# A change to a kernel

A Trainium2 kernel in Tile. Each change is traced through the code before it is run; then its result is given, and at the end why.

## The inputs

From the reference program:

~~~python
D_MODEL = 1024
BATCH = 1
SEQ = 512
DEPTH = 2
GRID_W = 64
D_GROUP = 256
N_GROUPS = 4
D_MIX = N_GROUPS * D_GROUP
HEAD_DIM = 64
CONV_A_WIDTH = 31
CONV_B_WIDTH = 3
SWA_Q_HEADS = D_GROUP // HEAD_DIM
SWA_KV_HEADS = 2
SWA_WINDOW = 128
SWA_BLOCK = 128
NA_HEADS = D_GROUP // HEAD_DIM
NA_KH_MAX = 8
NA_KW = 16
ROPE_THETA = 10000.0
EPS = 1e-6
NEG_INF = -1e30
SPLIT_SIZES = (
    D_GROUP, D_GROUP, D_GROUP,
    D_GROUP, D_GROUP, D_GROUP, D_GROUP,
    SWA_Q_HEADS * HEAD_DIM, SWA_KV_HEADS * HEAD_DIM,
    SWA_KV_HEADS * HEAD_DIM, D_GROUP,
    NA_HEADS * HEAD_DIM, NA_HEADS * HEAD_DIM,
    NA_HEADS * HEAD_DIM, D_GROUP,
)
D_IN = sum(SPLIT_SIZES)
POOL_GROUPS = 4
POOL_GROUP_DIM = D_MODEL // 16
POOL_WIDTH = POOL_GROUPS * POOL_GROUP_DIM
POOL_WINDOWS = (2, 4, 8, 16)
MLA_HEADS = 8
MLA_NOPE_DIM = D_MODEL // 16
MLA_ROPE_DIM = D_MODEL // 32
MLA_V_DIM = D_MODEL // 16
MLA_Q_RANK = 3 * D_MODEL // 8
MLA_KV_RANK = D_MODEL // 4
Q_BLOCK = 128
LRU_HEADS = 4
def setup_inputs(seed=0):
    out = dict(first_inputs(seed))
    for name, value in second_inputs(seed + 1).items():
        if name != "x":
            out[name + "_2"] = value
    return out
def setup_inputs(seed=0):
    import zlib
    import numpy as np
    out = dict(_drawn_inputs(seed))
    spreads = {}
    factors = {'conv_a_b': 4.096,
     'ln_a_g': 3.239,
     'ln_a_b': 8.0,
     'swa_sink': 8.0,
     'na_rpb': 8.0,
     'g_q_2': 8.0,
     'g_kv_2': 6.788,
     'b_lru_a_2': 48.336,
     'b_lru_x_2': 23.309,
     'b_gate_2': 8.0}
    for name, (base, spread) in spreads.items():
        noise = np.random.default_rng([zlib.crc32(name.encode()), seed]).standard_normal(out[name].shape)
        drawn = base * np.exp(spread * noise) if base else spread * noise
        out[name] = __import__('jax').numpy.asarray(drawn.astype(out[name].dtype))
    for name, factor in factors.items():
        out[name] = (out[name] * factor).astype(out[name].dtype)
    return out
~~~

## The kernel

This version passes the check below. Parts that the changes do not touch are left out, as marked.

~~~python
from contextlib import ExitStack
import numpy as np
import concourse.bass as bass
import concourse.tile as tile
from concourse import mybir
from concourse._compat import with_exitstack
F32 = mybir.dt.float32
F32R = mybir.dt.float32r
I32 = mybir.dt.int32
AF = mybir.ActivationFunctionType
ALU = mybir.AluOpType
PSUM = bass.MemoryType.PSUM
P = 128
S = 512
D = 1024
KD = D // P
DEPTH = 2
EPS = 1e-6
NEG = -1e30
FLOOR = -3.0e38
CH = 1024
WORK = 8
PROBS = 2
RAW, WBUF = 2, 3
FIRST = (14, 15)
AU, AV, AZ, BB, BC, BX, BZ, CQ, CK, CV, CZ, DQ, DK, DV, DZ = 0, 2, 4, 6, 8, 10, 12, 14, 16, 17, 18, 20, 22, 24, 26
SWA_ORDER = (0, 2, 1, 3)
_VECS = [
    ("norm_g", DEPTH, D), ("conv_a_b", DEPTH, 256), ("ln_a_g", DEPTH, 256), ("ln_a_b", DEPTH, 256),
    ("final_norm_g", 1, D), ("g_mix_2", DEPTH, D), ("pool_scale_2", DEPTH, 256), ("g_q_2", DEPTH, 384),
    ("g_kv_2", DEPTH, 256), ("conv_b_2", DEPTH, 256), ("b_lru_a_2", DEPTH, 256), ("b_lru_x_2", DEPTH, 256),
    ("lru_lambda_2", DEPTH, 256), ("b_gate_2", DEPTH, 3072), ("g_ffn_2", DEPTH, D),
]
_CONVS = [("conv_a_w", DEPTH, 31), ("conv_b_w", DEPTH, 3), ("conv_w_2", DEPTH, 4)]
HEADED = ("w_pool_grp_2", "w_lru_a_2", "w_lru_x_2")
VCOL = {}
_n = 0
for _name, _l, _w in _VECS:
    VCOL[_name] = (_n, _w // P)
    _n += _l * _w // P
for _name, _l, _w in _CONVS:
    VCOL[_name] = (_n, 2 * _w)
    _n += _l * 2 * _w
NVEC = _n
@with_exitstack
def two_blocks(ctx: ExitStack, tc: tile.TileContext, g: dict):
    nc = tc.nc
    V, A, G, T = nc.vector, nc.scalar, nc.gpsimd, nc.tensor
    cst = ctx.enter_context(tc.tile_pool(name="cst", bufs=1))
    wp = ctx.enter_context(tc.tile_pool(name="wp", bufs=1))
    ap_ = ctx.enter_context(tc.tile_pool(name="act", bufs=1))
    ps = ctx.enter_context(tc.tile_pool(name="ps", bufs=1, space=PSUM))
    cnt = [0]
    def uniq(n):
        cnt[0] += 1
        return f"{n}_{cnt[0]}"
    def work(n="w", shape=(P, S), dt=F32):
        return ap_.tile(list(shape), dt, tag="work", name=uniq(n), bufs=WORK)
    def gate(n="g", shape=(P, S), dt=F32):
        return ap_.tile(list(shape), dt, tag="gate", name=uniq(n), bufs=16)
    def hl(n="hl", dt=F32R):
        return ap_.tile([P, S], dt, tag="hl", name=uniq(n), bufs=32)
    def small(n="s", dt=F32):
        return ap_.tile([P, 8], dt, tag="small", name=uniq(n), bufs=24)
    def mmps(n="mm"):
        return ps.tile([P, S], F32, tag="mm", name=uniq(n), bufs=3)
    def auxps(n="aux"):
        return ps.tile([P, S], F32, tag="t", name=uniq(n), bufs=2)
    def scps(n="sc"):
        return ps.tile([P, S], F32, tag="sc", name=uniq(n), bufs=2)
    def tps(n="t"):
        return ps.tile([P, S], F32, tag="t", name=uniq(n), bufs=2)
    def ops(n="o"):
        return ps.tile([P, S], F32, tag="o", name=uniq(n), bufs=1)
    x = [ap_.tile([P, S], F32, tag=f"x{k}", name=f"x{k}", bufs=1) for k in range(KD)]
    vec = cst.tile([P, NVEC], F32, name="vec")
    nc.sync.dma_start(out=vec, in_=g["vec"])
    nc.sync.dma_start(out=x[0], in_=g["xT"][0:P, :])
    def col(name, l, c):
        o, w = VCOL[name]
        o += l * w + c
        return vec[:, o : o + 1]
    def const(name, shape):
        t = cst.tile(list(shape), F32, name="c_" + name)
        nc.sync.dma_start(out=t, in_=g[name])
        return t
    ones = cst.tile([P, 1], F32, name="ones")
    G.memset(ones, 1.0)
    ones_r = cst.tile([P, P], F32R, name="ones_r")
    A.activation(ones_r, ones.to_broadcast([P, P]), AF.Copy)
    def split(src, hi, lo, scale=None, n=None):
        if scale is None:
            A.activation(hi, src, AF.Copy)
            V.tensor_tensor(lo, src, hi.bitcast(F32), op=ALU.subtract)
        else:
            A.activation(hi, src, AF.Copy, scale=scale)
            V.scalar_tensor_tensor(lo, src, scale, hi.bitcast(F32), op0=ALU.mult, op1=ALU.subtract)
    def split_tile(src, scale=None, n="h"):
        hi, lo = hl(n + "h"), hl(n + "l")
        split(src, hi, lo, scale)
        return hi, lo
    def weights(dram, kk, m):
        n = kk * m
        raw = wp.tile([P, CH], F32, tag="raw", name=uniq("raw"), bufs=RAW)
        nc.sync.dma_start(out=raw[:, :n], in_=dram)
        hi = wp.tile([P, CH], F32R, tag="whi", name=uniq("whi"), bufs=WBUF)
        lo = wp.tile([P, CH], F32R, tag="wlo", name=uniq("wlo"), bufs=WBUF)
        split(raw[:, :n], hi[:, :n], lo[:, :n])
        h = hi[:, :n].rearrange("p (k m) -> p k m", k=kk)
        l = lo[:, :n].rearrange("p (k m) -> p k m", k=kk)
        return h, l
    def mm3(out, terms, first=True, last=True):
        n = len(terms)
        for i, ((wh, wl), (xh, xl)) in enumerate(terms):
            T.matmul(out, lhsT=wh, rhs=xh, start=(first and i == 0), stop=False)
            T.matmul(out, lhsT=wh, rhs=xl, start=False, stop=False)
            T.matmul(out, lhsT=wl, rhs=xh, start=False, stop=(last and i == n - 1))
    def gemm(dram, xs, order=None):
        kk = len(xs)
        h, l = weights(dram, kk, P)
        out = mmps()
        mm3(out, [((h[:, k, :], l[:, k, :]), xs[k]) for k in order or range(kk)])
        return out
    def ahead(drams, xs, banks):
        outs = [bank() for bank in banks]
        ws = [weights(d, KD, P) for d in drams[:2]]
        for ks in (range(KD - 1), range(KD - 1, KD)):
            for out, (h, lo) in zip(outs, ws):
                for k in ks:
                    mm3(out, [((h[:, k, :], lo[:, k, :]), xs[k])], k == 0, k == KD - 1)
        h, lo = weights(drams[2], KD, P)
        mm3(outs[2], [((h[:, k, :], lo[:, k, :]), xs[k]) for k in range(KD)])
        return outs
    def token_sums(parts):
        p = auxps("ss")
        for b in range(4):
            for i, t in enumerate(parts):
                T.matmul(p[:, b : b + 1], lhsT=t[:, b * P : (b + 1) * P], rhs=ones,
                         start=(i == 0), stop=(i == len(parts) - 1))
        return p[:, :4]
    def mean_eps(ss, n):
        v = small("v")[:, : ss.shape[1]]
        V.tensor_scalar(v, ss, 1.0 / n, EPS, op0=ALU.mult, op1=ALU.add)
        return v
    def rsqrt(v):
        y, t = small("y")[:, : v.shape[1]], small("t")[:, : v.shape[1]]
        V.tensor_scalar(y.bitcast(I32), v.bitcast(I32), 1, None, op0=ALU.arith_shift_right)
        V.tensor_scalar(y.bitcast(I32), y.bitcast(I32), -1.0, float(0x5F3759DF), op0=ALU.mult, op1=ALU.add)
        for _ in range(3):
            V.tensor_tensor(t, y, y, op=ALU.mult)
            V.scalar_tensor_tensor(t, t, -0.5, v, op0=ALU.mult, op1=ALU.mult)
            V.scalar_tensor_tensor(y, t, 1.5, y, op0=ALU.add, op1=ALU.mult)
        return y
    def spread(y, n="rstd"):
        yh, yl = small("yh", dt=F32R)[:, :4], small("yl", dt=F32R)[:, :4]
        V.tensor_copy(yh, y)
        V.tensor_tensor(yl, y, yh.bitcast(F32), op=ALU.subtract)
        p = auxps("sp")
        dh, dl = work("dh", dt=F32R), work("dl", dt=F32R)
        for b in range(4):
            V.tensor_scalar(dh[:, b * P : (b + 1) * P], ident, yh[:, b : b + 1].bitcast(F32), None, op0=ALU.mult)
        for b in range(4):
            V.tensor_scalar(dl[:, b * P : (b + 1) * P], ident, yl[:, b : b + 1].bitcast(F32), None, op0=ALU.mult)
        T.matmul(p, lhsT=ones_r, rhs=dh, start=True, stop=False)
        T.matmul(p, lhsT=ones_r, rhs=dl, start=False, stop=True)
        r = ap_.tile([P, S], F32, tag="rstd", name=uniq(n), bufs=3)
        A.activation(r, p, AF.Copy)
        return r
    def rstd_of(parts, n):
        return spread(rsqrt(mean_eps(token_sums(parts), n)))
    class SumSq:
        def __init__(self, eng=G):
            self.acc, self.last, self.eng = None, None, eng
        def add(self, src, scale=1.0):
            sq = work("sq")[:, : src.shape[1]]
            A.activation(sq, src, AF.Square, scale=scale)
            if self.last is not None:
                if self.acc is None:
                    self.acc = self.last
                else:
                    new = work("sqa")[:, : src.shape[1]]
                    self.eng.tensor_tensor(new, self.acc, self.last, op=ALU.add)
                    self.acc = new
            self.last = sq
        def parts(self):
            if self.acc is None:
                return [self.last]
            new = work("sqa")[:, : self.last.shape[1]]
            V.tensor_tensor(new, self.acc, self.last, op=ALU.add)
            return [new]
    def transpose_into(out, in_):
        T.matmul(out, lhsT=in_, rhs=ident, is_transpose=True, start=True, stop=True)
    def rope(t, cos, sin, out, copy):
        rot = work("rot")
        for r in range(4):
            copy(rot[32 * r : 32 * r + 32], t[32 * (r ^ 1) : 32 * (r ^ 1) + 32])
        V.tensor_tensor(rot, rot, sin, op=ALU.mult)
        V.tensor_tensor(out, t, cos, op=ALU.mult)
        V.tensor_tensor(out, out, rot, op=ALU.add)
    def acopy(out, in_):
        A.activation(out, in_, AF.Copy)
    class Probs:
        def __init__(self, keys):
            self.keys = keys
            self.off = [0]
            for b0, b1 in keys:
                self.off.append(self.off[-1] + (b1 - b0) * P)
        def rows(self, i):
            return self.p[:, self.off[i] : self.off[i + 1]]
        def block(self, i, b):
            o = self.off[i] + (b - self.keys[i][0]) * P
            return self.p[:, o : o + P]
        def softmax(self, score, mask_of, scale, sinks=None, norm=A):
            self.p = ap_.tile([P, 10 * P], F32, tag="prob", name=uniq("p"), bufs=PROBS)
            m, sm = small("m")[:, :4], small("sm")[:, :4]
            for i, (b0, b1) in enumerate(self.keys):
                sc = scps()
                n = (b1 - b0) * P
                score(sc[:, :n], i, b0, b1)
                V.tensor_tensor_reduce(out=self.rows(i), in0=sc[:, :n], in1=mask_of(i), scale=1.0, scalar=FLOOR,
                                       op0=ALU.add, op1=ALU.max, accum_out=m[:, i : i + 1])
                if i == 1:
                    yield
            nm = small("nm")[:, :4]
            if sinks is None:
                V.tensor_scalar(nm, m, -scale, None, op0=ALU.mult)
            else:
                V.tensor_scalar(nm, m, -scale, sinks[1], op0=ALU.mult, op1=ALU.min)
            yield
            for i in range(4):
                A.activation(self.rows(i), self.rows(i), AF.Exp, bias=nm[:, i : i + 1], scale=scale,
                             accum_out=sm[:, i : i + 1])
            if sinks is not None:
                es = small("es")[:, :4]
                A.activation(es, nm, AF.Exp, bias=sinks[0])
# ... lines 236 to 238 left out
            for i in range(4):
                if norm is A:
                    A.activation(self.rows(i), self.rows(i), AF.Copy, scale=rs[:, i : i + 1])
                else:
                    V.tensor_scalar(self.rows(i), self.rows(i), rs[:, i : i + 1], None, op0=ALU.mult)
            yield
    def pv_pair(heads, out):
        keys = heads[0][0].keys
        blocks = [(i, b) for i, (b0, b1) in enumerate(keys) for b in range(b0, b1)]
        for u in range(0, len(blocks), 2):
            pt = tps()
            at = {}
            for j, (pr, _) in enumerate(heads):
                for e, (i, b) in enumerate(blocks[u : u + 2]):
                    at[j, e] = slice((2 * j + e) * P, (2 * j + e + 1) * P)
                    transpose_into(pt[:, at[j, e]], pr.block(i, b))
            t = ap_.tile([P, S], F32, tag="pth", name=uniq("pt"), bufs=4)
            A.activation(t, pt, AF.Copy)
            for e, (i, b) in enumerate(blocks[u : u + 2]):
                for j, (_, v) in enumerate(heads):
# ... lines 259 to 262 left out
    def gated(z_ps, R):
        z = work("z")
        V.tensor_tensor(z, z_ps, R, op=ALU.mult)
        t = work("tz")
        A.activation(t, z, AF.Tanh, scale=0.5)
        zz = work("zz")
        V.scalar_tensor_tensor(zz, t, 1.0, z, op0=ALU.add, op1=ALU.mult)
        return zz
    def scaled(p, R, n="e", alloc=work):
        t = alloc(n)
        V.tensor_tensor(t, p, R, op=ALU.mult)
        return t
    first_w, first, xs = {}, {}, []
    for k in range(KD):
        if k:
            nc.sync.dma_start(out=x[k], in_=g["xT"][k * P : (k + 1) * P, :])
        if k < len(FIRST):
            first_w[FIRST[k]] = weights(g["w_in"][0, FIRST[k]], KD, P)
            first[FIRST[k]] = mmps()
        xs.append(split_tile(x[k], col("norm_g", 0, k), "x"))
    for j in range(KD + len(FIRST) - 1):
        for i, c in enumerate(FIRST):
            k = j - i
            if 0 <= k < KD:
                h, lo = first_w[c]
                mm3(first[c], [((h[:, k, :], lo[:, k, :]), xs[k])], k == 0, k == KD - 1)
    ident = const("ident", (P, P))
    sq = SumSq(V)
    for k in range(KD):
        sq.add(x[k])
    hvec = cst.tile([P, NVEC], F32, name="hvec")
    V.tensor_scalar(hvec, vec, 0.5, None, op0=ALU.mult)
    def hcol(name, l, c):
        o, w = VCOL[name]
        o += l * w + c
        return hvec[:, o : o + 1]
    R = rstd_of(sq.parts(), D)
    class Side:
        def __init__(self, pieces):
            self.pieces, self.got = dict(pieces), {}
            self.order = [n for n, _ in pieces]
        def __getitem__(self, name):
            if name not in self.got:
                self.got[name] = self.pieces[name]()
            return self.got[name]
        def beside(self, main, steps, taps=(), per=0):
            taps = iter(taps)
            done = 0
            for n, _ in enumerate(main):
                while done < len(self.order) and done * steps <= n * len(self.order):
                    self[self.order[done]]
                    done += 1
                for _ in range(per):
                    next(taps, lambda: None)()
            for name in self.order:
                self[name]
    for l in range(DEPTH):
        def proj(c):
            return first.pop(c) if c in first else gemm(g["w_in"][l, c], xs)
        y = [None] * 8
        def finish_y(c, src):
            y[c] = split_tile(src, None, "y")
        def values(t, alloc, n):
            tp = tps()
            for b in range(4):
                transpose_into(tp[:, b * P : (b + 1) * P], t[:, b * P : (b + 1) * P])
            v = alloc(n)
            A.activation(v, tp, AF.Copy)
            return v
        def queries(t, alloc, n):
            out = []
            for j in range(2):
                q = alloc(n)
                a, b = slice(64 * j, 64 * j + 64), slice(64 - 64 * j, 128 - 64 * j)
                split(t[a], q[a], q[b])
                out.append(q)
            return out
        def keys(t, alloc, n):
            out = []
            for j in range(2):
                h, lo = alloc(n), alloc(n)
                a, b = slice(64 * j, 64 * j + 64), slice(64 - 64 * j, 128 - 64 * j)
                A.activation(h[a], t[a], AF.Copy)
                A.activation(h[b], t[a], AF.Copy)
                V.tensor_tensor(lo[a], t[a], h[a].bitcast(F32), op=ALU.subtract)
                V.tensor_tensor(lo[b], t[a], h[a].bitcast(F32), op=ALU.subtract)
                out.append((h, lo))
            return out
        def band(i):
            return max(i - 1, 0), min(i + 2, 4)
        band_keys = [band(i) for i in range(4)]
        def scores(q, k, j):
            def f(out, i, b0, b1):
                for part in range(2):
                    T.matmul(out, lhsT=q[j][:, i * P : (i + 1) * P], rhs=k[j][part][:, b0 * P : b1 * P],
                             start=(part == 0), stop=(part == 1))
            return f
        def swa_m(i):
            b0, b1 = band(i)
            return swa_mask[:, (b0 - i + 1) * P : (b1 - i + 1) * P]
        def g32(n):
            return gate(n, dt=F32R)
        ts = [scaled(proj(CQ + c), R, "cq") for c in range(2)]
# ... lines 366 to 368 left out
        if l == 0:
            swa_mask = const("swa_mask", (P, 3 * P))
            sink = cst.tile([P, 2 * 4], F32, name="sink")
            nc.sync.dma_start(out=sink, in_=g["sink"].to_broadcast([P, 8]))
            nsink = cst.tile([P, 2 * 4], F32, name="nsink")
# ... lines 374 to 385 left out
        def tap(acc, pad, c, k):
            V.scalar_tensor_tensor(acc, pad[:, k : k + S], hcol("conv_a_w", l, c * 31 + k), acc,
                                   op0=ALU.mult, op1=ALU.add)
        for c in range(2):
# ... lines 390 to 393 left out
            pad = ap_.tile([P, S + 64], F32, tag="pad", name=uniq("pad"), bufs=3)
# ... lines 395 to 397 left out
            acc = ap_.tile([P, S], F32, tag="hc", name=uniq("hc"), bufs=2)
# ... lines 399 to 416 left out
        def scaled_tiles(p, n):
            t = work(n)
            V.tensor_tensor(t.rearrange("p (j r c) -> p r j c", j=4, r=8), p.rearrange("p (r j c) -> p r j c", j=4, r=8),
                            R.rearrange("p (r j c) -> p r j c", j=4, r=8), op=ALU.mult)
            return t
# ... lines 422 to 436 left out
        def biases(c):
            out = []
            for h in (2 * c, 2 * c + 1):
                mid, ends = gate("bmid"), gate("bends")
                nc.sync.dma_start(out=mid[:, :384], in_=g["rpb"][l, h, :, :384])
                nc.sync.dma_start(out=ends, in_=g["rpb"][l, h, :, 384:])
                out.append((mid, ends))
            return out
        def scaled_keys(c):
            t = scaled_tiles(proj(DK + c), "dkr")
            A.activation(t, t, AF.Copy, scale=0.125)
            return keys(t, g32, "dk")
        def conv_b(c):
            xb = scaled(proj(BX + c), R, "bx")
            cb = scaled(proj(BC + c), R, "bc")
            pad = ap_.tile([P, S + 64], F32, tag="pad", name=uniq("padb"), bufs=3)
            G.memset(pad[:, :1], 0.0)
            G.memset(pad[:, S + 1 : S + 2], 0.0)
            V.tensor_tensor(pad[:, 1 : S + 1], cb, xb, op=ALU.mult)
            return pad
        def gate_b(c):
            pad = side["xb", c]
            acc = work("convb")
            V.tensor_scalar(acc, pad[:, 0:S], col("conv_b_w", l, c * 3), None, op0=ALU.mult)
            for k in range(1, 3):
                V.scalar_tensor_tensor(acc, pad[:, k : k + S], col("conv_b_w", l, c * 3 + k), acc,
                                       op0=ALU.mult, op1=ALU.add)
            bg = scaled(proj(BB + c), R, "bb")
            V.tensor_tensor(bg, acc, bg, op=ALU.mult)
            return bg
        def finish_b(c):
            zz = gated(proj(BZ + c), R)
            V.tensor_tensor(zz, side["hb", c], zz, op=ALU.mult)
            finish_y(2 + c, zz)
# ... lines 471 to 487 left out
        def finish_a(c):
            side["ln", 0]
            zz = gated(proj(AZ + c), R)
            V.tensor_tensor(zz, hc[c], zz, op=ALU.mult)
            finish_y(c, zz)
# ... lines 493 to 505 left out
        def attention():
            yield from swa(side)
            yield from na(side)
        side.beside(attention(), 52, taps, 2)
        sq = SumSq()
        last = l == DEPTH - 1
# ... lines 512 to 525 left out
        first = dict(zip(cs, ahead([g["w_in_2"][0, c] if last else g["w_in"][l + 1, c] for c in cs], xs, (scps, scps, ops))))
        v1 = mean_eps(token_sums(sq.parts()), D)
        if not last:
            R = spread(rsqrt(v1))
        else:
# ... lines 531 to 533 left out
            R = spread(rsqrt(v2))
# ... lines 535 to 541 left out
    sp4 = cst.tile([P, nl], F32, name="sp4")
    t0, t1, t2, t3 = (cst.tile([P, nl], F32, name=f"spt{i}") for i in range(4))
    A.activation(t0, lam, AF.Abs)
    A.activation(t0, t0, AF.Exp, scale=-1.0)
    V.tensor_scalar(t1, t0, 2.0, None, op0=ALU.add)
    V.reciprocal(t1, t1)
    V.tensor_tensor(t1, t0, t1, op=ALU.mult)
    V.tensor_tensor(t2, t1, t1, op=ALU.mult)
    V.memset(t3, 1.0 / 19)
    for k in range(17, 0, -2):
        V.tensor_tensor(t3, t3, t2, op=ALU.mult)
        V.tensor_scalar(t3, t3, 1.0 / k, None, op0=ALU.add)
    V.tensor_tensor(t3, t3, t1, op=ALU.mult)
    V.tensor_scalar(t0, lam, -1.0, 0.0, op0=ALU.mult, op1=ALU.max)
    V.scalar_tensor_tensor(sp4, t3, 2.0, t0, op0=ALU.mult, op1=ALU.add)
    V.tensor_scalar(sp4, sp4, 4.0, None, op0=ALU.mult)
    invc = cst.tile([P, 2, 16], F32, name="invc")
    nc.sync.dma_start(out=invc, in_=g["invc"])
    for l in range(DEPTH):
        bdt = cst.tile([P, 6, P], F32, tag="bd", name=uniq("bd"), bufs=1)
        nc.sync.dma_start(out=bdt, in_=g["bd"][l])
        bd = {(n, c): bdt[:, 2 * i + c, :] for i, n in enumerate(HEADED) for c in range(2)}
        def proj(c):
            return first.pop(c) if c in first else gemm(g["w_in_2"][l, c], xs)
        cos, sin = gate("cos"), gate("sin")
        nc.sync.dma_start(out=cos, in_=g["cos32"])
        nc.sync.dma_start(out=sin, in_=g["sin32"])
        kl, sqk = [], SumSq()
        for c in range(2):
            t = scaled(proj(5 + c), R, "kl")
            sqk.add(t)
            kl.append(t)
        Rk = rstd_of(sqk.parts(), 256)
        ql, sqq = [], SumSq()
        for c in range(3):
            t = scaled(proj(2 + c), R, "ql")
            sqq.add(t)
            ql.append(split_tile(t, col("g_q_2", l, c), "q"))
        Rq = rstd_of(sqq.parts(), 384)
        ckv = []
        for c in range(2):
            V.tensor_tensor(kl[c], kl[c], Rk, op=ALU.mult)
            ckv.append(split_tile(kl[c], col("g_kv_2", l, c), "c"))
        kr = scaled(proj(7), R, "kr")
        krr = work("krr")
        rope(kr, cos, sin, krr, acopy)
        v = [ap_.tile([P, S], F32, tag="hc", name=uniq("v"), bufs=2) if tt < 2 else hl("v", F32) for tt in range(4)]
        def values():
            vh, vl = weights(g["w_v"][l], 2, S)
            for tt in range(4):
                ts = slice(tt * P, (tt + 1) * P)
                p = mmps("vps")
                mm3(p, [((ckv[k][0][:, ts], ckv[k][1][:, ts]), (vh[:, k, :], vl[:, k, :])) for k in range(2)])
                A.activation(v[tt], p, AF.Copy)
        q, kt, qr = {}, {}, {}
        def qk(c):
            for j in range(2):
                q[2 * c + j], kt[2 * c + j] = gate("q"), gate("k")
            if c % 2 == 0:
                t = scaled(gemm(g["w_q"][l, 4 + c // 2], ql), Rq, "qr")
                qr[c // 2] = work("qrr")
                rope(t, cos, sin, qr[c // 2], acopy)
            for j in range(2):
                V.tensor_copy(q[2 * c + j][64:], qr[c // 2][64 * (c % 2) : 64 * (c % 2) + 64])
            p = gemm(g["w_q"][l, c], ql)
            for j in range(2):
                V.tensor_tensor(q[2 * c + j][0:64], p[64 * j : 64 * j + 64], Rq[64 * j : 64 * j + 64], op=ALU.mult)
            p = gemm(g["w_k"][l, c], ckv)
            for j in range(2):
                A.activation(kt[2 * c + j][0:64], p[64 * j : 64 * j + 64], AF.Copy)
                A.activation(kt[2 * c + j][64:], krr[64 * j : 64 * j + 64], AF.Copy)
        yo = []
        def mla(c):
            heads = []
            for h in (2 * c, 2 * c + 1):
                def score(out, i, b0, b1):
                    T.matmul(out, lhsT=q[h][:, i * P : (i + 1) * P], rhs=kt[h][:, b0 * P : b1 * P], start=True, stop=True)
                pr = Probs([(0, i + 1) for i in range(4)])
                yield from pr.softmax(score, lambda i: mla_mask[:, (3 - i) * P :], 96 ** -0.5, norm=V)
                heads.append((pr, lambda b, h=h: v[b][:, 64 * h : 64 * h + 64]))
            o = ops()
            yield from pv_pair(heads, o)
            ot = work("ot")
            A.activation(ot, o, AF.Copy)
            yo.append(split_tile(ot, None, "o"))
        ypool = {}
        def pool(c):
            pu = ap_.tile([P, S + 64], F32, tag="pad", name=uniq("padp"), bufs=3)
# ... lines 630 to 633 left out
            w = 1
            wins = (2, 4) if c == 0 else (8, 16)
            while w < wins[1]:
                nxt = ap_.tile([P, S + 64], F32, tag="pad", name=uniq("padd"), bufs=3)
# ... lines 638 to 641 left out
                for j in range(2):
                    if w == wins[j]:
# ... lines 644 to 646 left out
                        V.tensor_scalar(mixed[r0 : r0 + 64, 16:], cur[r0 : r0 + 64, 32 : S + 16], 1.0 / w, None,
                                        op0=ALU.mult)
            V.tensor_tensor(mixed, mixed, pu[:, 16 : S + 16], op=ALU.subtract)
            p = auxps("pool")
            T.matmul(p, lhsT=bd["w_pool_grp_2", c], rhs=mixed, start=True, stop=True)
            t = work("yp")
            A.activation(t, p, AF.Copy, scale=col("pool_scale_2", l, c))
            ypool[c] = split_tile(t, None, "yp")
        ylru, lru = {}, {}
        def lru_in(c):
            pu = ap_.tile([P, S + 64], F32, tag="pad", name=uniq("padl"), bufs=3)
            G.memset(pu[:, :3], 0.0)
            V.tensor_tensor(pu[:, 3 : S + 3], proj(8 + c), R, op=ALU.mult)
            u = work("u")
            V.tensor_scalar(u, pu[:, 0:S], col("conv_w_2", l, c * 4), col("conv_b_2", l, c), op0=ALU.mult, op1=ALU.add)
            for k in range(1, 4):
                V.scalar_tensor_tensor(u, pu[:, k : k + S], col("conv_w_2", l, c * 4 + k), u, op0=ALU.mult, op1=ALU.add)
            p = auxps("ga")
            T.matmul(p, lhsT=bd["w_lru_a_2", c], rhs=u, start=True, stop=True)
            tr = work("tr")
            A.activation(tr, p, AF.Tanh, bias=hcol("b_lru_a_2", l, c), scale=0.5)
            p = auxps("gx")
            T.matmul(p, lhsT=bd["w_lru_x_2", c], rhs=u, start=True, stop=True)
            ti = work("ti")
            A.activation(ti, p, AF.Tanh, bias=hcol("b_lru_x_2", l, c), scale=0.5)
            V.scalar_tensor_tensor(ti, ti, 1.0, u, op0=ALU.add, op1=ALU.mult)
            V.tensor_scalar(tr, tr, 1.0, sp4[:, 2 * l + c : 2 * l + c + 1], op0=ALU.add, op1=ALU.mult)
            a = work("a")
            A.activation(a, tr, AF.Exp, scale=-1.0)
            A.activation(tr, tr, AF.Tanh)
            a2 = ap_.tile([P, S + 64], F32, tag="pad", name=uniq("a2"), bufs=3)[:, :S]
            A.activation(a2, a, AF.Square)
            V.scalar_tensor_tensor(a2, a2, 1.0, tr, op0=ALU.add, op1=ALU.mult)
            lru[c] = (a, a2, ti)
        def lru_scan():
            for c in range(2):
                a2 = lru[c][1]
                A.activation(a2, a2, AF.Sqrt, scale=0.25)
            for c in range(2):
                a, a2, ti = lru[c]
                V.tensor_tensor(ti, ti, a2, op=ALU.mult)
                V.tensor_tensor_scan(a2, a, ti, 0.0, op0=ALU.mult, op1=ALU.add)
                ylru[c] = split_tile(a2, None, "yl")
        tg1 = {}
        def gate_of(i, m, alloc):
            lg = scaled(proj(10 + 8 * i + m), R, "lg")
            t = alloc("tg")
            A.activation(t, lg, AF.Tanh, bias=hcol("b_gate_2", l, 8 * i + m), scale=0.5)
            return t
        def early_gate(m):
            tg1[m] = gate_of(1, m, gate)
        pieces = [(("pool", c), lambda c=c: pool(c)) for c in range(2)] + [(("lru", c), lambda c=c: lru_in(c)) for c in range(2)]
        pieces += [(("scan", 0), lru_scan)]
        pieces += [(("gate", m), lambda m=m: early_gate(m)) for m in range(KD)]
        side = Side(pieces)
        def heads():
            for c in range(4):
                for i, _ in enumerate(mla(c)):
                    yield
                    if i == 4 and c < 2:
                        qk(c + 2)
                        yield
        side["pool", 0]
        values()
        qk(0)
        side["pool", 1]
        qk(1)
        side.beside(heads(), 42)
        mg = []
        for m in range(KD):
            tg = {0: gate_of(0, m, work), 2: gate_of(2, m, work), 1: tg1[m]}
            h, lo = weights(g["w_br"][l, m], 8, P)
            acc = None
            for i, k0, ops_ in ((0, 0, ypool), (2, 6, ylru), (1, 2, yo)):
                p = mmps("br")
                mm3(p, [((h[:, k0 + k, :], lo[:, k0 + k, :]), ops_[k]) for k in range(len(ops_))])
                t = work("mgt")
                V.scalar_tensor_tensor(t, tg[i], 1.0, p, op0=ALU.add, op1=ALU.mult)
                if acc is None:
                    acc = t
                else:
                    V.tensor_tensor(acc, acc, t, op=ALU.add)
            hi, lo = gate("mh", dt=F32R), gate("ml", dt=F32R)
            split(acc, hi, lo)
            mg.append((hi, lo))
        sq = SumSq()
        hs = []
        for m in range(KD):
            p = gemm(g["w_out_2"][l, m], mg)
            V.scalar_tensor_tensor(x[m], p, 0.5, x[m], op0=ALU.mult, op1=ALU.add)
            sq.add(x[m])
            hs.append(split_tile(x[m], col("g_ffn_2", l, m), "h"))
        sums = sq
        sq = SumSq()
        nxs = []
        last = l == DEPTH - 1
        for qt in range(4):
            f = []
            for c in range(8):
                p = gemm(g["w_ff1_2"][l, 8 * qt + c], hs)
                t = work("relu")
                A.activation(t, p, AF.Relu)
                V.tensor_tensor(t, t, t, op=ALU.mult)
                hi, lo = gate("fh", dt=F32R), gate("fl", dt=F32R)
                split(t, hi, lo)
                f.append((hi, lo))
                if qt == 0 and c == 1:
                    rf = rsqrt(mean_eps(token_sums(sums.parts()), D))
                    V.tensor_tensor(rf, rf, rf, op=ALU.mult)
                    Rf2 = spread(rf)
            if last and qt == 3:
                break
            for m in range(KD):
                p = gemm(g["w_ff2_2"][l, qt, m], f)
                t = work("ff")
                V.tensor_tensor(t, p, Rf2, op=ALU.mult)
                V.tensor_tensor(x[m], x[m], t, op=ALU.add)
                if qt == 3:
                    sq.add(x[m])
                    nxs.append(split_tile(x[m], col("g_mix_2", l + 1, m), "x"))
        if not last:
            xs = nxs
            first = dict(zip((5, 6, 2), ahead([g["w_in_2"][l + 1, c] for c in (5, 6, 2)], xs, (scps, scps, ops))))
            R = rstd_of(sq.parts(), D)
    gf = []
    for h in range(2):
        t = ap_.tile([P, S + 64], F32, tag="pad", name=uniq("gf"), bufs=3)[:, :S]
        nc.sync.dma_start(out=t, in_=g["g_final"][:, h * S : (h + 1) * S].to_broadcast([P, S]))
        gf.append(t)
    ss = small("ssh")
    first_half = []
    for h in range(2):
        ws = []
        for k in range(0, KD, 2):
            raw = wp.tile([P, CH], F32, tag="raw", name=uniq("raw"), bufs=RAW)
            nc.sync.dma_start(out=raw.rearrange("p (j m) -> p j m", j=2), in_=g["w_last"][:, h, k : k + 2])
            ws += [split_tile(raw[:, S * i : S * i + S], None, "wf") for i in range(2)]
        for b in range(4):
            ts = slice(b * P, (b + 1) * P)
            tp = scps()
            for j in range(4):
                transpose_into(tp[:, j * P : (j + 1) * P], x[4 * h + j][:, ts])
            xt = work("xt")
            A.activation(xt, tp, AF.Copy)
            p = mmps("last")
            mm3(p, [((f[k][0][:, ts], f[k][1][:, ts]), ws[k]) for k in range(KD)])
            if h == 0 and b % 2 == 0:
                pair = ap_.tile([P, 10 * P], F32, tag="prob", name=uniq("yh"), bufs=PROBS)
            yh = pair[:, S * (b % 2) : S * (b % 2) + S] if h == 0 else xt
            V.scalar_tensor_tensor(yh, p, rf[:, b : b + 1], xt, op0=ALU.mult, op1=ALU.add)
            sq = work("sq")
            A.activation(sq, yh, AF.Square, accum_out=ss[:, 4 * h + b : 4 * h + b + 1])
            (V, G)[h].tensor_tensor(yh, yh, gf[h], op=ALU.mult)
            if h == 0:
                first_half.append(yh)
                continue
            v = small("v")[:, :1]
            V.tensor_tensor(v, ss[:, b : b + 1], ss[:, 4 + b : 5 + b], op=ALU.add)
            r = rsqrt(mean_eps(v, D))
            o0 = first_half[b]
            V.tensor_scalar(yh, yh, r, None, op0=ALU.mult)
            A.activation(o0, o0, AF.Copy, scale=r)
            nc.sync.dma_start(out=g["out"][ts, S:], in_=yh)
            nc.sync.dma_start(out=g["out"][ts, :S], in_=o0)
def _tiled(w, cols=None):
    n, k, e = w.shape
    return w.reshape(n, k // P, P, e // P, P).transpose(0, 3, 2, 1, 4)
def _rope_tables(half):
    pos = np.arange(S, dtype=np.float32)
    d = 2 * half
    inv = (10000.0 ** (-np.arange(0, d, 2, dtype=np.float32).astype(np.float64) / d)).astype(np.float32)
    ang = (pos[:, None] * inv[None, :]).astype(np.float32).astype(np.float64)
    c, s = np.cos(ang).astype(np.float32).T, np.sin(ang).astype(np.float32).T
    sign = np.where(np.arange(P) // 32 % 2 == 0, -1.0, 1.0).astype(np.float32)[:, None]
    return np.tile(c, (P // half, 1)), np.tile(s, (P // half, 1)) * sign
def _constants():
# ... lines 823 to 835 left out
def _pack(a):
    cols = []
    for name, l, w in _VECS:
        cols.append(a[name].reshape(l * w // P, P).T)
    for name, l, w in _CONVS:
        cols.append(a[name].reshape(l, w, 2, P).transpose(3, 0, 2, 1).reshape(P, l * 2 * w))
    return np.concatenate(cols, axis=1)
def _layout(a):
    d = {"xT": a["x"][0].T, "vec": _pack(a)}
    heads = [64 * h + i for h in SWA_ORDER for i in range(64)]
    cols = np.arange(3584)
    cols[1792:2048] = 1792 + np.array(heads)
    cols[2304:2560] = 2304 + np.array(heads)
    d["w_in"] = _tiled(a["w_in"][:, :, cols])
    rows = np.arange(D)
    rows[512:768] = 512 + np.array(heads)
    d["w_out"] = _tiled(a["w_out"][:, rows, :])
    d["sink"] = a["swa_sink"].reshape(1, 8)
    pad = np.concatenate([a["na_rpb"], np.full((DEPTH, 4, 15, 1), NEG, np.float32)], axis=3)
    qr, qc = np.arange(P)[:, None] // 16, np.arange(P)[:, None] % 16
    rows, cols = [], []
    for j, tiles in ((1, (0, 1, 2)), (0, (0, 1)), (3, (2, 3))):
        key = np.concatenate([np.arange(P) + P * t for t in tiles])[None, :]
        kr, kc = key % P // 16, 16 * (key // P) + key % 16
        c0 = np.clip(16 * j + qc - 8, 0, 48)
        ok = (kc >= c0) & (kc < c0 + 16)
        rows.append(np.broadcast_to(kr - qr + 7, ok.shape))
        cols.append(np.where(ok, np.clip(kc - 16 * j - qc, -15, 15) + 15, 31))
    d["rpb"] = pad[:, :, np.concatenate(rows, axis=1), np.concatenate(cols, axis=1)]
    w = a["w_in_2"]
    k1, k2 = w[..., 896:912], w[..., 912:928]
    z = np.zeros_like(k1)
    d["w_in_2"] = _tiled(np.concatenate([w[..., :896], k1, z, k2, z, z, k1, z, k2, w[..., 928:]], axis=2))
    wq = a["w_q_up_2"].reshape(DEPTH, 384, 8, 96)
    d["w_q"] = _tiled(np.concatenate([wq[..., :64].reshape(DEPTH, 384, 512), wq[..., 64:].reshape(DEPTH, 384, 4, 2, 2, 16).transpose(0, 1, 2, 4, 3, 5).reshape(DEPTH, 384, 256)], axis=2))
    wk = a["w_kv_up_2"].reshape(DEPTH, 256, 8, 128)
    d["w_k"] = _tiled(wk[..., :64].reshape(DEPTH, 256, 512))
    d["w_v"] = wk[..., 64:].reshape(DEPTH, 2, P, 512).transpose(0, 2, 1, 3)
    d["w_br"] = _tiled(np.concatenate([a["w_pool_proj_2"], a["w_mla_o_2"], a["w_lru_proj_2"]], axis=1))
    d["w_out_2"] = _tiled(a["w_out_2"])
    d["w_ff1_2"] = _tiled(a["w_ff1_2"])
    d["w_ff2_2"] = a["w_ff2_2"].reshape(DEPTH, 4, 8, P, 8, P).transpose(0, 1, 4, 3, 2, 5)
    d["w_last"] = a["w_ff2_2"][-1, 3 * D :].reshape(KD, P, 2, S).transpose(1, 2, 0, 3)
    d["g_final"] = a["g_final_2"].reshape(1, D)
    bd = np.zeros((DEPTH, P, 6, P), np.float32)
    for i, n in enumerate(HEADED):
        for h in range(4):
            r = slice(64 * (h % 2), 64 * (h % 2) + 64)
            bd[:, r, 2 * i + h // 2, r] = a[n][:, h]
    d["bd"] = bd
    d.update(_constants())
    return {n: np.ascontiguousarray(v) for n, v in d.items()}
def kernel(**inputs):
    import concourse.bacc as bacc
    from concourse.bass_utils import run_bass_kernel_spmd
    arrays = _layout({n: np.asarray(v) for n, v in inputs.items()})
    nc = bacc.Bacc("TRN2", target_bir_lowering=False, num_devices=1)
    g = {}
    for n, v in arrays.items():
        g[n] = nc.dram_tensor("in_" + n, v.shape, mybir.dt.from_np(v.dtype), kind="ExternalInput").ap()
    g["out"] = nc.dram_tensor("out", (S, D), F32, kind="ExternalOutput").ap()
    with tile.TileContext(nc) as tc:
        two_blocks(tc, g)
    r = run_bass_kernel_spmd(nc, [{"in_" + n: v for n, v in arrays.items()}], core_ids=[0])
    return r.results[0]["out"][None]
~~~

## The check

Each version is built for the chip and then run in the instruction-level simulator with its race detector on. The run must end, and the outputs must be finite and agree with the reference within bounds. A version can fail by a data race, a semaphore race, a deadlock, NaN or inf, wrong values, a read of memory that it has not written, or a refusal by the build. The simulator fills memory that was never written with NaN and refuses most reads of bytes that still belong to an earlier tile. Tile gives a tile its slot at its first write; tiles of one tag take their slots in the order in which the code first writes them, while other ready work may be reordered; a deadlock over slots is found when the kernel is built.

## Change 1, to the kernel above

~~~diff
--- before.py
+++ after.py
@@ -12,6 +12,7 @@
 PSUM = bass.MemoryType.PSUM
 P = 128
 S = 512
+HS = S // 2
 D = 1024
 KD = D // P
 DEPTH = 2
@@ -21,7 +22,7 @@
 CH = 1024
 WORK = 8
 PROBS = 2
-RAW, WBUF = 2, 3
+RAW, WBUF = 4, 4
 FIRST = (14, 15)
 AU, AV, AZ, BB, BC, BX, BZ, CQ, CK, CV, CZ, DQ, DK, DV, DZ = 0, 2, 4, 6, 8, 10, 12, 14, 16, 17, 18, 20, 22, 24, 26
 SWA_ORDER = (0, 2, 1, 3)
@@ -121,6 +122,78 @@
         out = mmps()
         mm3(out, [((h[:, k, :], l[:, k, :]), xs[k]) for k in order or range(kk)])
         return out
+    def moving_parts(b1, b2, odd, o):
+        d1, d2 = work("d1"), work("d2")
+        V.tensor_tensor(d1[:, :HS], b1[:, HS:], b1[:, :HS], op=ALU.subtract)
+        V.tensor_tensor(d1[:, HS:], b2[:, HS:], d1[:, :HS], op=ALU.subtract)
+        V.tensor_tensor(d2[:, :HS], b2[:, HS:], b1[:, HS:], op=ALU.subtract)
+        V.tensor_tensor(d2[:, HS:], b2[:, :HS], d1[:, HS:], op=ALU.subtract)
+        split(b1[:, :HS], odd[0][:, o : o + HS], odd[1][:, o : o + HS])
+        out = [tuple(t[:, o : o + HS] for t in odd)]
+        for t in (b2, d1, d2):
+            pair = split_tile(t, None, "h")
+            out += [tuple(p[:, :HS] for p in pair), tuple(p[:, HS:] for p in pair)]
+        return dict(zip((1, 2, 3, 5, 6, 7, 4), out))
+    class Unit:
+        def __init__(self, w1, w2, hs):
+            self.w, self.hs = (w1, w2), hs
+        def product(self, out, n, wt, first, last):
+            h, lo = wt
+            for j in range(4):
+                ks = slice(j * P, (j + 1) * P)
+                xh, xl = self.hs[j][n]
+                T.matmul(out, lhsT=h[:, ks], rhs=xh, start=(first and j == 0), stop=False, skip_group_check=True)
+                T.matmul(out, lhsT=h[:, ks], rhs=xl, start=False, stop=False, skip_group_check=True)
+                T.matmul(out, lhsT=lo[:, ks], rhs=xh, start=False, stop=(last and j == 3), skip_group_check=True)
+        def load(self):
+            def parts(src, n=CH, tags=("whi", "wlo"), pool=wp, bufs=WBUF):
+                hi = pool.tile([P, n], F32R, tag=tags[0], name=uniq("uh"), bufs=bufs)
+                lo = pool.tile([P, n], F32R, tag=tags[1], name=uniq("ul"), bufs=bufs)
+                split(src, hi, lo)
+                return [(hi[:, i : i + S], lo[:, i : i + S]) for i in range(0, n, S)]
+            raws = []
+            for w in self.w:
+                raw = wp.tile([P, CH], F32, tag="raw", name=uniq("raw"), bufs=RAW)
+                nc.sync.dma_start(out=raw.rearrange("p (k m) -> p k m", k=KD), in_=w)
+                raws.append(raw)
+            a11, a12 = raws[0][:, :S], raws[0][:, S:]
+            a21, a22 = raws[1][:, :S], raws[1][:, S:]
+            s1 = ap_.tile([P, 10 * P], F32, tag="prob", name=uniq("s1"), bufs=PROBS)[:, :CH]
+            s2 = ap_.tile([P, 10 * P], F32, tag="prob", name=uniq("s2"), bufs=PROBS)[:, :CH]
+            G.tensor_tensor(s1[:, :S], a21, a22, op=ALU.add)
+            G.tensor_tensor(s1[:, S:], s1[:, :S], a11, op=ALU.subtract)
+            G.tensor_tensor(s2[:, :S], a12, s1[:, S:], op=ALU.subtract)
+            G.tensor_tensor(s2[:, S:], a11, a21, op=ALU.subtract)
+            w = self.wt = {}
+            w[1], w[2] = parts(raws[0])
+            w[5], w[6] = parts(s1)
+            w[3], w[7] = parts(s2)
+            (w[4],) = parts(a22, S, ("pth", "pth"), ap_, 4)
+        def keep(self, p):
+            t = work("keep")[:, :HS]
+            A.activation(t, p, AF.Copy)
+            return t
+        def one(self):
+            self.load()
+            self.a, b, self.c = mmps("ua")[:, :HS], tps("ub")[:, :HS], scps("uc")[:, :HS]
+            self.top, self.bottom = work("top"), work("bottom")
+            self.product(self.a, 1, self.wt[1], True, True)
+            p1 = self.keep(self.a)
+            self.product(b, 2, self.wt[2], True, True)
+            V.tensor_tensor(self.top[:, :HS], b, p1, op=ALU.add)
+            self.product(self.c, 5, self.wt[5], True, True)
+            self.p5 = self.keep(self.c)
+        def two(self):
+            self.product(self.a, 6, self.wt[6], False, True)
+            p16 = self.keep(self.a)
+            self.product(self.c, 3, self.wt[3], False, True)
+            V.tensor_tensor(self.top[:, HS:], self.c, p16, op=ALU.add)
+        def three(self):
+            self.product(self.a, 7, self.wt[7], False, True)
+            V.tensor_tensor(self.bottom[:, HS:], self.a, self.p5, op=ALU.add)
+        def four(self):
+            self.product(self.a, 4, self.wt[4], False, True)
+            A.activation(self.bottom[:, :HS], self.a, AF.Relu)
     def ahead(drams, xs, banks):
         outs = [bank() for bank in banks]
         ws = [weights(d, KD, P) for d in drams[:2]]
@@ -730,40 +803,64 @@
             split(acc, hi, lo)
             mg.append((hi, lo))
         sq = SumSq()
-        hs = []
+        hs, halves, odd = [], [], None
         for m in range(KD):
             p = gemm(g["w_out_2"][l, m], mg)
             V.scalar_tensor_tensor(x[m], p, 0.5, x[m], op0=ALU.mult, op1=ALU.add)
             sq.add(x[m])
-            hs.append(split_tile(x[m], col("g_ffn_2", l, m), "h"))
+            t = work("hf")
+            A.activation(t, x[m], AF.Copy, scale=col("g_ffn_2", l, m))
+            halves.append(t)
+            if m % 2:
+                if m % 4 == 1:
+                    odd = hl("hah"), hl("hal")
+                hs.append(moving_parts(halves[m - 1], t, odd, m // 2 % 2 * HS))
         sums = sq
         sq = SumSq()
         nxs = []
         last = l == DEPTH - 1
-        for qt in range(4):
-            f = []
-            for c in range(8):
-                p = gemm(g["w_ff1_2"][l, 8 * qt + c], hs)
-                t = work("relu")
-                A.activation(t, p, AF.Relu)
-                V.tensor_tensor(t, t, t, op=ALU.mult)
-                hi, lo = gate("fh", dt=F32R), gate("fl", dt=F32R)
-                split(t, hi, lo)
-                f.append((hi, lo))
-                if qt == 0 and c == 1:
-                    rf = rsqrt(mean_eps(token_sums(sums.parts()), D))
-                    V.tensor_tensor(rf, rf, rf, op=ALU.mult)
-                    Rf2 = spread(rf)
+        units = [Unit(g["w_ff1_2"][l, 2 * u], g["w_ff1_2"][l, 2 * u + 1], hs) for u in range(16)]
+        def relu2(t, n):
+            if n:
+                V.scalar_tensor_tensor(t, t, 0.0, t, op0=ALU.max, op1=ALU.mult)
+            else:
+                A.activation(t, t, AF.Relu)
+                A.activation(t, t, AF.Square)
+            hi, lo = gate("fh", dt=F32R), gate("fl", dt=F32R)
+            split(t, hi, lo)
+            return hi, lo
+        f = {}
+        for u in range(17):
+            if u < 16:
+                units[u].one()
+            if u == 0:
+                rf = rsqrt(mean_eps(token_sums(sums.parts()), D))
+                V.tensor_tensor(rf, rf, rf, op=ALU.mult)
+                Rf2 = spread(rf)
+            if u:
+                units[u - 1].three()
+            if u < 16:
+                units[u].two()
+            if u:
+                units[u - 1].four()
+                f[2 * u - 1] = relu2(units[u - 1].bottom, 1)
+            if u % 4 or not u:
+                f[2 * u] = relu2(units[u].top, 0)
+                continue
+            qt = u // 4 - 1
+            fq = [f[8 * qt + c] for c in range(8)]
             if last and qt == 3:
                 break
             for m in range(KD):
-                p = gemm(g["w_ff2_2"][l, qt, m], f)
+                p = gemm(g["w_ff2_2"][l, qt, m], fq)
                 t = work("ff")
                 V.tensor_tensor(t, p, Rf2, op=ALU.mult)
                 V.tensor_tensor(x[m], x[m], t, op=ALU.add)
                 if qt == 3:
                     sq.add(x[m])
                     nxs.append(split_tile(x[m], col("g_mix_2", l + 1, m), "x"))
+            if u < 16:
+                f[2 * u] = relu2(units[u].top, 0)
         if not last:
             xs = nxs
             first = dict(zip((5, 6, 2), ahead([g["w_in_2"][l + 1, c] for c in (5, 6, 2)], xs, (scps, scps, ops))))
@@ -789,7 +886,7 @@
             xt = work("xt")
             A.activation(xt, tp, AF.Copy)
             p = mmps("last")
-            mm3(p, [((f[k][0][:, ts], f[k][1][:, ts]), ws[k]) for k in range(KD)])
+            mm3(p, [((fq[k][0][:, ts], fq[k][1][:, ts]), ws[k]) for k in range(KD)])
             if h == 0 and b % 2 == 0:
                 pair = ap_.tile([P, 10 * P], F32, tag="prob", name=uniq("yh"), bufs=PROBS)
             yh = pair[:, S * (b % 2) : S * (b % 2) + S] if h == 0 else xt
@@ -873,7 +970,7 @@
     d["w_v"] = wk[..., 64:].reshape(DEPTH, 2, P, 512).transpose(0, 2, 1, 3)
     d["w_br"] = _tiled(np.concatenate([a["w_pool_proj_2"], a["w_mla_o_2"], a["w_lru_proj_2"]], axis=1))
     d["w_out_2"] = _tiled(a["w_out_2"])
-    d["w_ff1_2"] = _tiled(a["w_ff1_2"])
+    d["w_ff1_2"] = _tiled(a["w_ff1_2"])[:, :, :, [0, 2, 4, 6, 1, 3, 5, 7], :]
     d["w_ff2_2"] = a["w_ff2_2"].reshape(DEPTH, 4, 8, P, 8, P).transpose(0, 1, 4, 3, 2, 5)
     d["w_last"] = a["w_ff2_2"][-1, 3 * D :].reshape(KD, P, 2, S).transpose(1, 2, 0, 3)
     d["g_final"] = a["g_final_2"].reshape(1, D)
@@ -889,7 +986,7 @@
     import concourse.bacc as bacc
     from concourse.bass_utils import run_bass_kernel_spmd
     arrays = _layout({n: np.asarray(v) for n, v in inputs.items()})
-    nc = bacc.Bacc("TRN2", target_bir_lowering=False, num_devices=1)
+    nc = bacc.Bacc("TRN2", target_bir_lowering=False, num_devices=1, dynamic_dma_scratch_size=1024)
     g = {}
     for n, v in arrays.items():
         g[n] = nc.dram_tensor("in_" + n, v.shape, mybir.dt.from_np(v.dtype), kind="ExternalInput").ap()
~~~

### Trace

1. The diff, in order.
- `HS = 256` is new.
- `RAW, WBUF = 4, 4` widens tags `raw`, `whi` and `wlo`.
- `moving_parts` writes `work` and `hl` tiles.
- `Unit` writes `raw`, `whi`/`wlo`, `prob`, `pth` and `work`, plus PSUM tags `mm`, `t` and `sc`.
- The `w_out_2` loop builds `halves`, `odd` and `hs`.
- The FFN loop runs over 17 values of `u`, and `f` becomes a dict.
- The last product reads `fq`.
- `w_ff1_2` has its k chunks permuted.
- The DMA scratch becomes 1024.

2. Is the permutation on the right axis? `_tiled` yields (layer, e chunk, k inner, k chunk, m), so axis 3 is the k chunk. After it, `raws[0][:, :S]` holds chunks 0,2,4,6 and `[:, S:]` holds 1,3,5,7. `product` takes chunk j against `self.hs[j]`, built from m = 2j and 2j+1. For j=3 the pair is chunks 6 and 7. Indices match.

3. Does the seven-product algebra give W·h? Let B11,B12 be the halves of `b1` and B21,B22 those of `b2`.
- Moving side: `d1` holds T1=B12-B11 and T2=B22-T1; `d2` holds T3=B22-B12 and B21-T2. The list order is B11, B21, B22, T1, T2, T3, B21-T2, and the keys `(1, 2, 3, 5, 6, 7, 4)` fit it.
- Weight side: `s1` = (a21+a22, that minus a11), keys 5 and 6. `s2` = (a12-S2, a11-a21), keys 3 and 7. Key 4 is a22.

4. Outputs.
- top left = P2+P1 = C11.
- `c` = P5+P3 and `p16` = P1+P6, so top right = P1+P6+P5+P3 = C12.
- `a` after `three` is P1+P6+P7; plus P5 it is C22.
- `four` adds a22(B21-T2), giving C21.

Expanding C21: a22 times (B21-T2) has the sign that makes the plus correct. For the bottom, `relu2(..., 1)` computes max(t,0)·t, and the half already passed through Relu is unchanged by the max. For the top, Relu then Square agrees. Values are right in exact arithmetic.

5. Does resuming with `start=False` after a stop add? The Trainium skill's PSUM page says that `last_mm` has no observable effect and that bits stay set until the next `first_mm` in that bank and quadrant. The bank of `a` belongs to one live tile, P1's first matmul set columns 0..255, and later products use exactly those columns. ScalarE and VectorE reads leave bits alone. `c` follows the same pattern. `skip_group_check=True` appears on every matmul of the unit.

6. PSUM slots. In iteration u, `a(u-1)` and `a(u)` hold two of three `mm` slots; at u=4 `four` frees `a(3)`, and eight gemms run beside `a(4)` with two slots. Would a rotating allocator block on `a(4)`? The slots come from a free pool at first write, and the passing `krr` outlives many later `work` tiles in an 8-slot tag, which rotation would not permit. `b` and `c` are short-lived: `c(u)` ends in `two`, before the next `one`. At u=0 `ss` and `sp` share tag `t` with an already consumed `b`.

7. `whi`/`wlo`, four slots. Each `load` writes three: keys 1/2, 5/6, 3/7. At `load(u)` the pair for 3/7 of u-1 still waits for `three(u-1)`, while 1/2 and 5/6 of u-1 are finished in `one` and `two`. Total 1+3 = 4, which fits exactly. At u=4 the gemms find three free. With u=0 and u=15 there is no greater load. Tag `pth`: two tiles for key 4 of u-1 plus two of u, 4 of 4; those of u-2 were read by `four(u-2)` in iteration u-1. `prob`: `s1` and `s2`, 2 of 2, both split inside the same `load`. `raw`: two per unit.

8. `hl`, 32 slots. `odd` is made at m=1 and m=5, four tiles; its offsets for m=1,3,5,7 are 0,256,0,256. Four calls make six more each: 24. Total 28. The operands of `w_br` and the old `xs` are read last before this loop. At u=16 in layer 0, the 16 `nxs` tiles follow `four(15)`, the last reader of `hs`. The last layer's `wf` tiles follow it too.

9. `gate`, 16 slots. `f[0]` follows the last reader of `mg`. At u=4, `f[7]` makes 16 tiles live; the gemms read `f[0..7]`, and only then does `if u < 16` write `f[8]`. At u=16 `f[31]` completes 24..31, no `f[32]` is wanted, and `fq` is set before the break, as the last product needs.

10. `work`, eight slots. At odd m: acc, last and the previous half are 3; `sq` and `sqa` briefly make 5; then back to 3, plus `t`, `d1`, `d2` = 6. At u=0: acc, last, `p1`, top are 4; later top, `p5`, new, `dh`, `dl` are 5. At u=1: `p5(0)`, top, `p5(1)`, bottom, `p16` are 5. Each request in code order finds a slot, so no cycle over slots appears.

11. Unwritten reads? Half tiles `keep` are read only in `[:, :HS]`. `top` gets its left half in `one` and its right half in `two` before `relu2`; `bottom` gets right then left. Each `whi` tile is filled across 1024 columns. None is read early.

12. Legality. GpSimd adds touch only `raw`, `s1` and `s2` in SBUF, and no PSUM. Each VectorE add from PSUM has one PSUM input. Matmul outputs are 256 fp32 columns in one bank, and F32R operands come through `split`. The DMA target is [128,8,128], the shape of the `w_ff1_2` slice, and indices reach 31 of 32.

13. Space per partition, in bytes. wp: 12·4096 = 49152. act: x 16384, work 16384, gate 32768, hl 65536, small 768, rstd 6144, prob 10240, pth 8192, pad 6912, hc 4096, together 167424. cst: vec and hvec 2·1192 = 2384, ones_r and ident 1024, swa_mask 1536, mla_mask about 2048, bd 3072, invc 128 and little tiles about 260, near 10450. Sum about 227030. The skill gives 224 KiB active, 229376; less 1024 scratch, 228352 if the parameter counts bytes per partition. Margin is about 1300. Before, the sum was 16384 lower against about 212,800, about 2,150 spare. Unseen allocations well under 1300 bytes fit; larger ones may not. Lines left out keep this open, as they do `_constants`. No DMA in the printed lines is issued from GpSimd, so the small ring has no printed user.

14. Precision. Differences of two or three blocks are formed in fp32 and then split into high and low parts, so error grows by a small factor only.

15. Weighing. No fault was established. The riskiest new access is `self.product(self.a, 7, self.wt[7], False, True)` after the next unit's `load`; four `whi` slots and the retained written bits of `a` close it. The remaining doubt is the SBUF total. The forecast is a pass.

Verdict before the run: it passes the check (chance of passing: 82 in 100).

### Result

The version passed the check. It also gave the right result on a Trainium2 chip.

## Why change 1 passed

A near version deadlocked:

~~~text
DeadlockException: Deadlock detected!
Tile padp_2316_11403 (needed by I-11404, InstMemset from kernel.py::703) is waiting for a slot of tag 'pad' of pool 'act' (bufs=3); all of that tag's slots are held by padd_2284_11278, padd_2285_11283, padp_2278_11243.
Tile fh_1732_8190 (needed by I-8192, InstActivation from kernel.py::94) is waiting for a slot of tag 'gate' of pool 'act' (bufs=16); all of that tag's slots are held by fh_1636_7646, fh_1658_7764, fh_1660_7782, fh_1682_7900, fh_1684_7918, fh_1706_8036, fh_1708_8054, fh_1730_8172, fl_1637_7647, fl_1659_7765, fl_1661_7783, fl_1683_7901, fl_1685_7919, fl_1707_8037, fl_1709_8055, fl_1731_8173.
[cut]
~~~

From that version to this one:

~~~diff
--- before.py
+++ after.py
@@ -143,7 +143,7 @@
                 ks = slice(j * P, (j + 1) * P)
                 xh, xl = self.hs[j][n]
-                T.matmul(out, lhsT=h[:, ks], rhs=xh, start=(first and j == 0), stop=False)
-                T.matmul(out, lhsT=h[:, ks], rhs=xl, start=False, stop=False)
-                T.matmul(out, lhsT=lo[:, ks], rhs=xh, start=False, stop=(last and j == 3))
+                T.matmul(out, lhsT=h[:, ks], rhs=xh, start=(first and j == 0), stop=False, skip_group_check=True)
+                T.matmul(out, lhsT=h[:, ks], rhs=xl, start=False, stop=False, skip_group_check=True)
+                T.matmul(out, lhsT=lo[:, ks], rhs=xh, start=False, stop=(last and j == 3), skip_group_check=True)
         def load(self):
             def parts(src, n=CH, tags=("whi", "wlo"), pool=wp, bufs=WBUF):
@@ -842,9 +842,9 @@
             if u < 16:
                 units[u].two()
-                f[2 * u] = relu2(units[u].top, 0)
             if u:
                 units[u - 1].four()
                 f[2 * u - 1] = relu2(units[u - 1].bottom, 1)
             if u % 4 or not u:
+                f[2 * u] = relu2(units[u].top, 0)
                 continue
             qt = u // 4 - 1
@@ -860,4 +860,6 @@
                     sq.add(x[m])
                     nxs.append(split_tile(x[m], col("g_mix_2", l + 1, m), "x"))
+            if u < 16:
+                f[2 * u] = relu2(units[u].top, 0)
         if not last:
             xs = nxs
~~~

The tightest place is the `gate` tag, with 16 slots and two tiles per `relu2`. The first eight gemms of `w_ff2_2` need `f[0]` to `f[7]`, which is all 16 slots. `if u % 4 or not u:` skips `f[2 * u]` at u=4, so `f[7]` gets the last pair. The gemms then read all eight, and `f[8]` is written only under `if u < 16:` after them.

The near version wrote `f[2 * u]` right after `units[u].two()`, so at u=4 `f[8]` came before `f[7]`. Its message fits: `fh_1732` waits while eight `fh` and eight `fl` tiles hold the tag. Counted in code order they are f[0], f[2], f[1], f[4], f[3], f[6], f[5] and, as `fh_1730`/`fl_1731`, f[8]. `f[7]` needs a slot, the slots free only when the gemms have read, and each gemm needs `f[7]`. The `pad` wait concerns later-numbered tiles and is likely downstream.

The rule is from the code and the message: tiles of one tag take slots in written order. The added `skip_group_check=True` has no part in this deadlock; its absence alone is not run. The resumed sums in `self.a` and `self.c` rest on the PSUM page: bits stay set until the next `first_mm`.

The trace in hindsight. Step 9 decided it, with the 16-slot count and `f[8]` after the gemms.

Step 10 is false twice. "later top, p5, new, dh, dl are 5": `new` is last read by `token_sums`, before `dh` is written, so four are live. "p5(0), top, p5(1), bottom, p16 are 5": `three` reads `p5(0)` before `two` writes `p16`, so four are live. Neither alters the slot verdict.

Step 13 recounts about right, but it guessed `mla_mask` at 2048 and the unit of the scratch parameter, and rested on left-out lines. Step 6 leaned on `krr` in the passing code. Step 14 is false in "two or three blocks": `d2[:, HS:]` (B21-T2) and `s2[:, :S]` (a12-S2) each combine four blocks. Its "small factor" was a guess. The result settles that space suffices, that the slots resolve and that the values agree within bounds, on the chip too.

To carry over. When a software-pipelined loop stores results in a shared slot tag, count the tiles live at the first consumer that needs the whole group. When the group fills the tag, check that no tile of the next group is written before the group's last member.
